# A change to a kernel

A Trainium2 kernel in raw Bass. Each change is traced through the code before it is run; then its result is given, and at the end why.

## The inputs

From the reference program:

~~~python
D_MODEL = 1024
BATCH = 1
SEQ = 256
DEPTH = 1
HEAD_DIM = 64
N_Q_HEADS = 8
N_KV_HEADS = 2
Q_PER_KV = N_Q_HEADS // N_KV_HEADS
ATTN_WIDTH = N_Q_HEADS * HEAD_DIM
KV_WIDTH = N_KV_HEADS * HEAD_DIM
WINDOW = 128
ATTN_BLOCK = WINDOW
ROPE_THETA = 10000.0
CONV_WIDTH = D_MODEL - ATTN_WIDTH
CONV_K = 3
IN_PROJ_WIDTH = ATTN_WIDTH + 2 * KV_WIDTH + 3 * CONV_WIDTH
SPLITS = (ATTN_WIDTH, ATTN_WIDTH + KV_WIDTH, ATTN_WIDTH + 2 * KV_WIDTH,
          ATTN_WIDTH + 2 * KV_WIDTH + CONV_WIDTH, ATTN_WIDTH + 2 * KV_WIDTH + 2 * CONV_WIDTH)
PEER_HEADS = 8
PEER_KEYS = 128
PEER_EXPERTS = PEER_KEYS * PEER_KEYS
PEER_TOPK = 16
PEER_QDIM = 256
PEER_HALF = PEER_QDIM // 2
PEER_CHUNK = 128
N_MOD = 6
EPS = 1e-6
NEG = -1e30
N_META = 16
S5_WIDTH = D_MODEL // 2
S5_GROUP = 16
S5_GROUPS = S5_WIDTH // S5_GROUP
S5_STATE = 64
DT_MIN = 1e-3
DT_MAX = 1e-1
M_HEADS = 4
M_DK = D_MODEL // 8
M_DV = D_MODEL // 4
M_QK_WIDTH = M_HEADS * M_DK
M_V_WIDTH = M_HEADS * M_DV
M_CHUNK = 64
def setup_inputs(seed=0):
    out = dict(first_inputs(seed))
    for name, value in second_inputs(seed + 1).items():
        if name != "x":
            out[name + "_2"] = value
    return out
def setup_inputs(seed=0):
    import zlib
    import numpy as np
    out = dict(_drawn_inputs(seed))
    spreads = {}
    factors = {'norm1_g': 6.857,
     'q_norm_g': 8.0,
     'k_norm_g': 8.0,
     'sinks': 64.0,
     'attn_out_g': 8.0,
     'conv_out_g': 8.0,
     'norm2_g': 8.0,
     'peer_wq': 3.906,
     'peer_subkeys': 3.933,
     'peer_u': 4.337,
     'peer_v': 3.873,
     'qk_conv_b_2': 8.0,
     's5_lambda_re_2': 64.0,
     's5_lambda_im_2': 58.248,
     's5_log_dt_2': 60.952,
     's5_b_re_2': 64.0,
     's5_b_im_2': 64.0,
     's5_c_re_2': 64.0,
     's5_c_im_2': 64.0,
     'm_norm_g_2': 7.803,
     'ln1_b_2': 2.681,
     'b_up_2': 4.607,
     'ln2_b_2': 2.759}
    for name, (base, spread) in spreads.items():
        noise = np.random.default_rng([zlib.crc32(name.encode()), seed]).standard_normal(out[name].shape)
        drawn = base * np.exp(spread * noise) if base else spread * noise
        out[name] = __import__('jax').numpy.asarray(drawn.astype(out[name].dtype))
    for name, factor in factors.items():
        out[name] = (out[name] * factor).astype(out[name].dtype)
    return out
~~~

## The kernel

This version passes the check below. Parts that the changes do not touch are left out, as marked.

~~~python
from contextlib import ExitStack
import math
import numpy as np
import concourse.bass as bass
from concourse import mybir
ALU = mybir.AluOpType
ACT = mybir.ActivationFunctionType
F32 = mybir.dt.float32
U32 = mybir.dt.uint32
I32 = mybir.dt.int32
X = mybir.AxisListType.X
P = 128
D = 1024
KD = D // P
SEQ = 256
TT = SEQ // P
META = 16
LEN = META + SEQ
HD = 64
NQ, NKV = 8, 2
QPK = NQ // NKV
AW = NQ * HD
QKW = (NQ + NKV) * HD
CW = D - AW
CT = CW // P
THETA = 10000.0
EPS = 1e-6
LN_EPS = 1e-5
NEG = -1e30
HEADS, KEYS, TOPK = 8, 128, 16
HP = 2 * HEADS
S5G, S5H, S5P = 32, 16, 64
SI = S5G * S5P // P
MH, DK, DV = 4, 128, 256
FF = 4 * D
ALPHA = 2.0 ** 0.25
LOWEST = -3.0e38
TWO_PI = 2.0 * math.pi
C1 = 6.28125
C2 = float(np.float32(np.round((TWO_PI - C1) * 2.0 ** 22) / 2.0 ** 22))
C3 = TWO_PI - C1 - C2
PI_IN = 3.1415925
RING = 3
CHUNK = 4096
BY_VECTOR = (2, 5, 8, 11, 14)
SUM_BANK = (0, 6)
USES = 64 // 8
GW = 12
STEPS = 8
NR = 8
ACC = 4
PACK = [("c", KD), ("conv_w", 3 * CT), ("conv_g", CT), ("b_uqk", 12), ("qk_w", 32), ("qk_b", 8),
        ("lam_re", SI), ("lam_im", SI), ("s5_d", 4), ("b_up", FF // P)]
PACK_AT, PACK_W = {}, 0
# ... lines 55 to 58 left out
def plan():
    chunks, groups = [], []
    def add(name, w, c, n, k0=0, kt=KD, gs=()):
        chunks.append((name, w, k0, kt, c, n))
        groups.append(list(gs))
    def ada(lo, hi):
        for i in range(lo, hi):
            add("ada", "ada_w", 512 * i, 512, gs=[("ada", i)])
# ... lines 67 to 95 left out
CHUNKS, GROUPS = plan()
LAST_USE = {i: gs[-1] for i, gs in enumerate(GROUPS) if gs}
LAST_WQ = max(i for i, c in enumerate(CHUNKS) if c[0] == "wq")
for _i, _nm in enumerate(("u1", "q21", "k21")):
    LAST_USE[LAST_WQ + 1 + _i] = (_nm, 3)
GROUP_NO = {}
# ... lines 102 to 104 left out
def build(nc, T, out):
    with ExitStack() as ctx:
        def sb(name, shape, dt=F32):
            return ctx.enter_context(nc.sbuf_tensor(name, shape, dt))
        def sem(name):
            return ctx.enter_context(nc.semaphore(name))
        def over(ap, axis, n):
            ap = ap.unsqueeze(axis)
            shape = list(ap.shape)
            shape[axis] = n
            return ap.broadcast_to(shape)
# ... lines 116 to 120 left out
        wk = sb("work", [P, 8704])
        G = sb("gathered", [P, GW * D])
        vec = sb("vectors", [P, 4 * D])
        pack = sb("pack", [P, PACK_W])
        ident = sb("ident", [P, P])
        ones = sb("ones", [P, P])
        mask = sb("mask", [P, 2, P])
        causal = sb("causal", [P, P])
        iota_t = sb("iota_t", [P, LEN])
        iota16 = sb("iota16", [P, TOPK])
        zeros = sb("zeros", [P, P])
        rope_t = sb("rope_t", [P, 4, TT, HD // 2])
        inv_freq = sb("inv_freq", [P, HD // 2])
        uT = sb("uT", [P, 4, LEN])
        next_idx = sb("next_idx", [P, 2 * TOPK], U32)
        next_gate = sb("next_gate", [P, 2 * TOPK])
# ... lines 137 to 150 left out
        psum = ctx.enter_context(nc.psum_tensor("psum", [P, 8, 512], F32))
        def pk(name):
            a, b = PACK_AT[name]
            return pack[:, a:b]
        crep = G[:, 0:1024].rearrange("p (k m) -> p k m", k=KD)
        qkv = G[:, 1024:2560].rearrange("p (t n) -> p t n", t=TT)
        qkr = G[:, 2560:3840].rearrange("p (t n) -> p t n", t=TT)
        S = G[:, 3840:4864].rearrange("p (j k) -> p j k", j=QPK)
# ... lines 159 to 161 left out
        attn = G[:, 7168:8192].rearrange("p (t n) -> p t n", t=TT)
        cbT = G[:, 8192:9216].rearrange("p (m n) -> p m n", m=CT)
        hp = G[:, 9216:10248].rearrange("p (m n) -> p m n", m=CT)
        cy = G[:, 10248:11272].rearrange("p (m n) -> p m n", m=CT)
        junk = wk[:, 0:1280]
        junk_a = wk[:, 1280:2304]
        rp = wk[:, 2304:3584].rearrange("p (n a b) -> p n a b", n=2, b=HD // 2)
        A1, A2, attn_g = vec[:, 0:D], vec[:, D:2 * D], vec[:, 2 * D:2 * D + AW]
        qg, kg = vec[:, 2560:2624], vec[:, 2624:2688]
        sinks = vec[:, 2688:2696]
        shift1, scale1, gate1, shift2, scale2, gate2 = (modr[:, D * i:D * (i + 1)] for i in range(6))
        qpT = wk[:, 0:4096].rearrange("p (a t) -> p a t", a=HP)
        skT = wk[:, 4096:6144].rearrange("p (a k) -> p a k", a=HP)
# ... lines 175 to 217 left out
        QW = 4 * LEN
        s5t = [wk[:, QW * i:QW * (i + 1)].rearrange("p (i n) -> p i n", i=4) for i in range(8)]
        PT = wk[:, 0:3072].rearrange("p (b h n) -> p b h n", b=3, h=MH)
# ... lines 221 to 229 left out
        turned = sem("turned")
        turn_read = sem("turn_read")
        row_full = [sem(f"row_full{i}") for i in range(NR)]
        slot_free = [sem(f"slot_free{i}") for i in range(NR)]
        S_ = {}
        def flag(name):
            if name not in S_:
                S_[name] = sem(name)
            return S_[name]
        def group_wait(eng, name, i):
            g = GROUP_NO[(name, i)]
            eng.wait_ge(bank_full[g % ACC], g // ACC + 1)
        def bank_of(name, i):
            return psum[:, GROUP_NO[(name, i)] % ACC, :]
        def read_out(ins, name, i):
            ins.then_inc(bank_free[GROUP_NO[(name, i)] % ACC], 1)
        block = ctx.enter_context(nc.Block())
        ss, sd, rs = (st[:, 2 * i:2 * i + 2] for i in range(3))
# ... lines 248 to 253 left out
        hrs = col2[:, 44:52]
        hbn = wk[:, 7168:7216].rearrange("p (a s) -> p a s", s=6)
        hmv = wk[:, 7216:7232].rearrange("p (a s) -> p a s", s=2)
        css = wk[:, 3584:3840]
        lr, th, thk, thc, mag, cosv, sinv, lbr, lbi, fr, fi, n2, ta, tb, ts_ = (
            s5c[:, i, :] for i in range(15))
        turns = []
        turns += [("h1", t, q) for t in range(TT) for q in range(2)]
        turns += [("qT", t, 0) for t in range(TT)] + [("kT", 0, 0), ("css", 0, 0)]
        for t in range(TT):
            for s in range(NKV):
                turns += [("P", t, 2 * s + b) for b in range(t + 1)]
        turns += [("m", t, 0) for t in range(TT)]
        turns += [("h2", t, q) for t in range(TT) for q in range(2)]
        turns += [("sc", t, b) for b in range(STEPS // TT) for t in range(TT)]
        turns += [("meta", 0, q) for q in range(2)]
        turns += [("h0", t, q) for t in range(TT) for q in range(2)]
        turns += [("if", c, 0) for c in range(2)] + [("bd", c, 0) for c in range(2)]
# ... lines 272 to 274 left out
        turn_no = {u: n for n, u in enumerate(turns)}
        def turn_bank(*u):
            return psum[:, 4 + turn_no[u] % 2, :]
        def turn_wait(eng, *u):
            eng.wait_ge(turned, turn_no[u] + 1)
        def turn_read_wait(eng, *u):
            eng.wait_ge(turn_read, turn_no[u] + 1)
        def read_wait(eng, name, i):
            g = GROUP_NO[(name, i)]
            eng.wait_ge(bank_free[g % ACC], g // ACC + 1)
        def tensor_rows(last):
            return [k for k in range(TOPK) if not (last and k in BY_VECTOR)]
        def tile_range(t):
            return (0 if t == 0 else META + P), META + (t + 1) * P
        def rowvec(name, lo, hi):
            return T[name][lo:hi].partition_broadcast(P)
        @block.sync
        def _(sp):
            for c, (_, w, k0, kt, col, n) in enumerate(CHUNKS):
                if c >= RING:
                    if c - RING in LAST_USE:
                        group_wait(sp, *LAST_USE[c - RING])
                    else:
                        sp.wait_ge(flag("down_used"), c - RING - (len(CHUNKS) - 8) + 1)
                dst = ring[:, c % RING, 0:kt * n].rearrange("p (k n) -> p k n", k=kt)
                src = T[w].rearrange("(k p) n -> p k n", p=P)[:, k0:k0 + kt, col:col + n]
                sp.dma_start(dst, src).then_inc(ring_full[c % RING], 16)
                if c == LAST_WQ + RING:
                    turn_read_wait(sp, "sc", TT - 1, 3)
                    for dst, name in ((ln0_g, "ln0_g_2"), (ln0_b, "ln0_b_2")):
                        sp.dma_start(dst, rowvec(name, 0, D)).then_inc(flag("in_ln0"), 16)
                    sp.dma_start(xmeta, T["meta_tokens_2"]).then_inc(flag("in_ln0"), 16)
                    sp.dma_start(bc_raw, T["s5_bc"]).then_inc(flag("in_bc"), 16)
                    for i, lo in enumerate((V0, O0, GS0, GM0)):
                        sp.dma_start(vec[:, D * i:D * (i + 1)], rowvec("b_in_2", lo, lo + D)).then_inc(
                            flag("in_bias2"), 16)
            for t in range(TT):
                sp.wait_ge(flag("fin_ready"), t + 1)
                sp.dma_start(out[t * P:(t + 1) * P, :], fin[:, t, :]).then_inc(flag("stored"), 16)
            sp.wait_ge(flag("stored"), 16 * TT)
        @block.gpsimd
        def _(pool):
            pool.memset(ident[:, :], 0.0)
            pool.memset(ones[:, :], 1.0)
            pool.memset(zeros[:, :], 0.0)
            pool.memset(mask[:, :, :], 0.0)
            pool.memset(causal[:, :], 1.0)
            pool.iota(iota_t[:, :], [[1, LEN]], base=0, channel_multiplier=0,
                      allow_small_or_imprecise_dtypes=True)
            pool.iota(iota16[:, :], [[1, TOPK]], base=0, channel_multiplier=0,
                      allow_small_or_imprecise_dtypes=True)
            for j in range(HD // 2):
                pool.memset(inv_freq[:, j:j + 1], float(np.float32(THETA) ** np.float32(-2.0 * j / HD)))
            pool.drain()
            pool.affine_select(out=ident[:, :], in_=ident[:, :], compare_op=ALU.not_equal, fill=1.0,
                               base=0, pattern=[[-1, P]], channel_multiplier=1)
            pool.affine_select(out=mask[:, 0, :], in_=mask[:, 0, :], compare_op=ALU.is_gt, fill=NEG,
                               base=0, pattern=[[1, P]], channel_multiplier=-1)
            pool.affine_select(out=mask[:, 1, :], in_=mask[:, 1, :], compare_op=ALU.is_ge, fill=NEG,
                               base=0, pattern=[[-1, P]], channel_multiplier=1)
            pool.affine_select(out=causal[:, :], in_=causal[:, :], compare_op=ALU.is_ge, fill=0.0,
                               base=0, pattern=[[1, P]], channel_multiplier=-1)
            pool.memset(eps_c, EPS)
            pool.memset(ln_eps_c, LN_EPS)
            pool.drain().then_inc(flag("consts"), 1)
            def gather_step(t, pair):
                for par in range(2):
                    for part, tab in enumerate(("peer_u", "peer_v")):
                        for k in range(TOPK):
                            at = 32 * par + TOPK * part + k
                            s = at % NR
                            if part == 0 and k == 0:
                                pool.wait_ge(flag("staged"), pair * 2 + (t * HEADS + par + 1))
                            pool.wait_ge(slot_free[s], pair * USES + (t * 4 * USES + at // NR + 1))
                            pool.sem_inc(flag("gather_cleared"), 1)
                            pool.indirect_dma_start(
                                rows[:, s, :], None, T[tab],
                                bass.IndirectOffsetOnAxis(ap=stage[:, par, k:k + 1], axis=0),
                            ).then_inc(row_full[s], 16)
            for t in range(TT):
                with pool.Fori(0, 4) as pair:
                    gather_step(t, pair)
            for t in range(3):
                for n in range(2):
                    read_wait(pool, "v2", 3 * n + t)
            pool.wait_ge(flag("in_bias2"), 64)
            pool.tensor_tensor(vtok[0:META, 0, :], vtok[0:META, 0, :], vec[0:META, 0:D], ALU.add)
            pool.tensor_tensor(vtok[:, 1:3, :], vtok[:, 1:3, :], over(vec[:, 0:D], 1, TT),
                               ALU.add).then_inc(flag("v_ready"), 1)
            for i, (nm, dst) in enumerate((("o2", otok), ("gs", gs), ("gm", gm))):
                for j in range(2 * TT):
                    read_wait(pool, nm, j)
                pool.tensor_tensor(dst, dst, over(vec[:, D * (i + 1):D * (i + 2)], 1, TT),
                                   ALU.add).then_inc(flag("gate_biased"), 1)
            pool.drain()
            pool.dma_start(m_norm, rowvec("m_norm_g_2", 0, D)).then_inc(flag("in_ln1"), 16)
            pool.dma_start(ln1_g, rowvec("ln1_g_2", 0, D)).then_inc(flag("in_ln1"), 16)
            pool.dma_start(ln1_b, rowvec("ln1_b_2", 0, D)).then_inc(flag("in_ln1"), 16)
            pool.wait_ge(flag("glu_read"), 1)
            pool.dma_start(ln2_g, rowvec("ln2_g_2", 0, D)).then_inc(flag("in_ln2"), 16)
            pool.dma_start(ln2_b, rowvec("ln2_b_2", 0, D)).then_inc(flag("in_ln2"), 16)
        @block.tensor
        def _(pe):
            used = [0]
            def begin_turn(*u):
                if turn_no[u] >= 2:
                    pe.wait_ge(turn_read, turn_no[u] - 1)
                return turn_bank(*u)
            def transpose_tile(name, t, src, rows_=P, ready=None):
                for q in range(2):
                    bank = begin_turn(name, t, q)
                    if ready and q == 0:
                        pe.wait_ge(*ready)
                    for j in range(4):
                        k = 4 * q + j
                        last = pe.transpose(bank[:, j * rows_:(j + 1) * rows_],
                                            src[:, k * P:(k + 1) * P], ident[0:rows_, 0:rows_])
                    last.then_inc(turned, 1)
            def next_chunk():
                c = used[0]
                used[0] += 1
                pe.wait_ge(ring_full[c % RING], 16 * (c // RING + 1))
                kt, n = CHUNKS[c][3], CHUNKS[c][5]
                return ring[:, c % RING, 0:kt * n].rearrange("p (k n) -> p k n", k=kt)
            def group(name, i, lhs, rhs, kt, m, n):
                g = GROUP_NO[(name, i)]
                if g >= ACC:
                    pe.wait_ge(bank_free[g % ACC], g // ACC)
                for k in range(kt):
                    last = pe.matmul(psum[0:m, g % ACC, 0:n], lhs(k), rhs(k),
                                     start=(k == 0), stop=(k == kt - 1))
                last.then_inc(bank_full[g % ACC], 1)
            def by_token(name, i, t, w, src, n=512, col=0, kt=KD, base=0, m=P):
                group(name, i, lambda k: src[:, k, base + t * P:base + t * P + m],
                      lambda k: w[:, k, col:col + n], kt, m, n)
            def by_feature(name, i, w, m, lo, hi):
                group(name, i, lambda k: w[:, k, m * P:(m + 1) * P], lambda k: featT[:, k, lo:hi],
                      KD, P, hi - lo)
            def ada(i):
                w = next_chunk()
                group("ada", i, lambda k: crep[:, k, :], lambda k: w[:, k, :], KD, P, 512)
            pe.wait_ge(flag("crep_ready"), 1)
            pe.wait_ge(flag("consts"), 1)
            for i in range(4):
                ada(i)
            def tile_by_tile(name, src, ready, products, turn=None, before=None):
                w = {}
                units = 1 if turn else 2
                def tile(t):
                    if turn:
                        turn(t)
                    else:
                        transpose_tile(name, t, src[:, t, :], ready=(flag(ready), t + 1))
                for t in range(TT):
                    if t == 0:
                        tile(0)
                        if before:
                            pe.wait_ge(flag(before), 1)
                    turn_read_wait(pe, name, t, units - 1)
                    for j, (nm, index, n) in enumerate(products):
                        if t == 0:
                            w[j] = next_chunk()
                        by_token(nm, index(t), t, w[j], featT, n=n)
                        if t == 0 and j == 0:
                            tile(1)
            def two_chunks(nm):
                return [(nm, lambda t: t, 512), (nm, lambda t: TT + t, 512)]
            def first_chunk(name, ready, nm):
                w = next_chunk()
                transpose_tile(name, 0, hbuf[:, 0, :], ready=(flag(ready), 1))
                turn_read_wait(pe, name, 0, 1)
                for t in range(TT):
                    lo, hi = t * P, (t + 1) * P
# ... lines 448 to 458 left out
                    if t == 0:
                        turn_read_wait(pe, name, 1, 1)
            tile_by_tile("h1", hbuf, "h1_ready", [("q1", lambda t: t, 512), ("kv1", lambda t: t, 256)])
            for nm in ("cb", "cc", "cu"):
                w = next_chunk()
                for m in range(4):
                    by_feature(nm, m, w, m, 0, SEQ)
            ada(4)
            ada(5)
            pe.wait_ge(flag("rope_done"), 1)
            for t in range(TT):
                bank = begin_turn("qT", t, 0)
                for j in range(QPK):
                    last = pe.transpose(bank[:, j * P:(j + 1) * P],
                                        qkr[:, t, j * P:(j + 1) * P], ident[:, :])
                last.then_inc(turned, 1)
            bank = begin_turn("kT", 0, 0)
            for t in range(TT):
                last = pe.transpose(bank[:, t * P:(t + 1) * P], qkr[:, t, AW:QKW], ident[:, :])
            last.then_inc(turned, 1)
            bank = begin_turn("css", 0, 0)
            pe.wait_ge(flag("conv_sq"), 1)
            for m in range(CT):
                last = pe.matmul(bank[:, 0:SEQ], ones[:, :], hp[:, m, 0:SEQ],
                                 start=(m == 0), stop=(m == CT - 1))
            last.then_inc(turned, 1)
            turn_read_wait(pe, "kT", 0, 0)
            unit = 0
            extra = [6, 7, 8, 9, 10, 11]
            for t in range(TT):
                nk = P * (t + 1)
                for s in range(NKV):
                    if unit:
                        pe.wait_ge(flag("O_read"), unit)
                    for j in range(QPK):
                        last = pe.matmul(psum[:, 6 + j // 2, (j % 2) * 256:(j % 2) * 256 + nk],
                                         qT[64 * s:64 * s + 64, t, j, :], kT[64 * s:64 * s + 64, 0:nk],
                                         start=True, stop=True)
                    last.then_inc(flag("S_full"), 1)
                    for _ in range(2 if unit < 2 else 1):
                        ada(extra.pop(0))
                    pe.wait_ge(flag("exp_done"), unit + 1)
                    for b in range(t + 1):
                        bank = begin_turn("P", t, 2 * s + b)
                        for j in range(QPK):
                            last = pe.transpose(bank[:, j * P:(j + 1) * P],
                                                S[:, j, b * P:(b + 1) * P], ident[:, :])
                        last.then_inc(turned, 1)
                    turn_read_wait(pe, "P", t, 2 * s + t)
                    for j in range(QPK):
                        for b in range(t + 1):
# ... lines 510 to 514 left out
            def turn_attention(t):
                bank = begin_turn("m", t, 0)
                pe.wait_ge(flag("attn_normed"), t + 1)
                for j in range(4):
                    last = pe.transpose(bank[:, j * P:(j + 1) * P], attn[:, t, j * P:(j + 1) * P],
                                        ident[:, :])
                last.then_inc(turned, 1)
            tile_by_tile("m", None, None, two_chunks("out1"), turn=turn_attention,
                         before="conv_merged")
            def score_step(b):
                for a in range(4 * b, 4 * b + 4):
                    read_wait(pe, "wq", a)
                for t in range(TT):
                    bank = begin_turn("sc", t, b)
                    for j in range(4):
                        last = pe.matmul(bank[:, j * KEYS:(j + 1) * KEYS],
                                         qpT[:, 4 * b + j, t * P:(t + 1) * P], skT[:, 4 * b + j, :],
                                         start=True, stop=True)
                    last.then_inc(turned, 1)
            first_chunk("h2", "h2_ready", "wq")
            pe.wait_ge(flag("in_sk"), 16)
# ... lines 536 to 543 left out
            def sum_step(t, pair, last=False):
                for par in range(2):
                    for j, k in enumerate(tensor_rows(last and par == 1)):
                        at = 32 * par + TOPK + k
                        s = at % NR
                        pe.wait_ge(row_full[s], pair * (16 * USES) + (t * 4 * USES + at // NR + 1) * 16)
                        pe.wait_ge(flag("diag_full"), pair * 32 + (t * 128 + 16 * par + j + 1))
                        for half in range(2):
                            mm = pe.matmul(psum[:, SUM_BANK[t] + half, :], diag[:, j % 8, :],
                                           rows[:, s, 512 * half:512 * (half + 1)],
                                           start=False, stop=False)
                            mm.then_inc((flag("diag_free"), slot_free[s])[half], 1)
            def sum_zero(t, start):
                for half in range(2):
                    mm = pe.matmul(psum[:, SUM_BANK[t] + half, :], zeros[:, :],
                                   hbuf[:, t, 512 * half:512 * (half + 1)], start=start, stop=not start)
                return mm
            in2_chunks = {}
            def tile_columns(nm, t):
                if t == 0:
                    in2_chunks[nm] = next_chunk()
                lo, hi = tile_range(t)
                for m in range(4):
                    by_feature(nm + str(t), m, in2_chunks[nm], m, lo, hi)
            pe.sem_inc(flag("diag_free"), 7)
            for t in range(TT):
# ... lines 570 to 573 left out
                else:
                    sum_step(t, 0)
                    transpose_tile("meta", 0, xmeta, rows_=META, ready=(flag("meta_ready"), 1))
                    transpose_tile("h0", 0, hbuf[:, 0, :], ready=(flag("h0_ready"), 1))
                    turn_read_wait(pe, "h0", 0, 1)
                    tile_columns("u", 0)
                    sum_step(t, 1)
# ... lines 581 to 616 left out
            def s5_out(q):
                pe.wait_ge(flag("state_ready"), q + 1)
                for i in range(4):
                    for c in range(2):
                        last = pe.matmul(psum[32 * i:32 * i + 32, 6, 0:SEQ], cd[:, c, 4 * q + i, :],
                                         s5t[4 + c][:, i, META:LEN], start=(c == 0), stop=(c == 1))
                last.then_inc(flag("y_full"), 1)
# ... lines 624 to 653 left out
            def glu(z, n, w):
                for t in range(TT):
                    by_token("glu", 4 * z + 2 * n + t, t, w, gyT, col=512 * n, kt=4)
# ... lines 657 to 678 left out
            def key_tiles(t):
                return [(b, META if b == 0 else P) for b in range(t + 2)]
            bank = begin_turn("den", 0, 0)
            for t in range(TT):
                for h in range(MH):
                    for b, nr in key_tiles(t):
                        last = pe.matmul(bank[:, MH * t + h:MH * t + h + 1],
                                         PT[0:nr, b, h, t * P:(t + 1) * P], ones[0:nr, 0:1],
                                         start=(b == 0), stop=(b == t + 1))
            last.then_inc(turned, 1)
            n = 0
            for t in range(TT):
# ... lines 691 to 727 left out
        def _(act):
            def load(dst, src, name):
                act.dma_start(dst, src).then_inc(flag(name), 16)
# ... lines 731 to 740 left out
            def root(dst, src, n, eps, name):
                act.activation(dst, src, ACT.Sqrt, scale=1.0 / n, bias=eps).then_inc(flag(name), 1)
            def row_root(src, t, scratch, n, name):
                act.activation(scratch, src, ACT.Square, accum_out=ss[:, t:t + 1])
                act.drain()
                root(sd[:, t:t + 1], ss[:, t:t + 1], n, eps_c, name)
                act.drain()
            act.wait_ge(flag("in_x"), 16)
            act.wait_ge(flag("consts"), 1)
            for t in range(TT):
                row_root(xres[:, t, :], t, junk_a, D, "n1_sd")
            act.wait_ge(flag("rope_reduced"), 1)
            act.activation(rope_t[:, 0:2, :, :], rope_t[:, 0:2, :, :], ACT.Sin).then_inc(
                flag("rope_tab"), 1)
            def read_turn(dst, src, *u, func=None, **kw):
                turn_wait(act, *u)
                ins = act.activation(dst, src, func, **kw) if func else act.copy(dst, src)
                ins.then_inc(turn_read, 1)
            def to_features(name, t, lo, width=P):
                for q in range(2):
                    src = turn_bank(name, t, q)[:, 0:4 * width].rearrange("p (j n) -> p j n", j=4)
                    read_turn(featT[:, 4 * q:4 * q + 4, lo:lo + width], src, name, t, q)
            def read_group(dst, name, i, n=512, m=P, func=None, **kw):
                group_wait(act, name, i)
                src = bank_of(name, i)[0:m, 0:n]
                ins = act.activation(dst, src, func, **kw) if func else act.copy(dst, src)
                read_out(ins, name, i)
# ... lines 768 to 780 left out
            for m in range(CT):
                read_group(cbT[:, m, :], "cb", m, n=SEQ)
            for m in range(CT):
                read_group(hp[:, m, 2:2 + SEQ], "cc", m, n=SEQ)
            act.wait_ge(flag("qk_ss"), 1)
            root(qrs, qss, HD, eps_c, "qk_sd")
            for t in range(TT):
                src = turn_bank("qT", t, 0).rearrange("p (j n) -> p j n", j=QPK)
                read_turn(qT[:, t, :, :], src, "qT", t, 0)
            read_turn(kT, turn_bank("kT", 0, 0)[:, 0:SEQ], "kT", 0, 0)
            read_turn(css, turn_bank("css", 0, 0)[:, 0:SEQ], "css", 0, 0, func=ACT.Sqrt,
                      scale=1.0 / CW, bias=eps_c)
            def read_attention(t):
                src = turn_bank("m", t, 0).rearrange("p (j n) -> p j n", j=4)
                read_turn(featT[:, 0:4, t * P:(t + 1) * P], src, "m", t, 0)
            unit = 0
            for t in range(TT):
                nk = P * (t + 1)
                for s in range(NKV):
                    act.wait_ge(flag("S_shifted"), unit + 1)
                    act.activation(S[:, :, 0:nk], S[:, :, 0:nk], ACT.Exp)
                    act.activation(esink, esink, ACT.Exp).then_inc(flag("exp_done"), 1)
                    for b in range(t + 1):
                        src = turn_bank("P", t, 2 * s + b).rearrange("p (j n) -> p j n", j=QPK)
                        read_turn(pT[:, b, :, :], src, "P", t, 2 * s + b)
                    unit += 1
# ... lines 807 to 815 left out
            def read_scores(b):
                for t in range(TT):
                    m = 4 * t + b
                    read_turn(sc[:, 512 * m:512 * (m + 1)], turn_bank("sc", t, b), "sc", t, b)
            def stage_first(m):
                act.wait_ge(flag("routed"), m + 1)
                act.copy(stage[:, 0, :], next_idx[:, 0:TOPK]).then_inc(flag("staged"), 1)
            for a in range(HP):
                read_group(qpT[:, a, :], "wq", a, n=SEQ)
# ... lines 825 to 834 left out
            def turn_tables():
                act.wait_ge(flag("turn_args"), 1)
                act.activation(turn_a, turn_ang_a, ACT.Sin)
                act.activation(turn_b[0], turn_ang_b[:, 0, :, :], ACT.Sin)
                act.activation(turn_b[1], turn_ang_b[:, 1, :, :], ACT.Sin).then_inc(flag("turn_tab"), 1)
            def expert_step(t, pair, more, between=None):
                h = pair * 2 + t * HEADS
                for par in range(2):
# ... lines 843 to 845 left out
                    if par == 0:
                        act.copy(stage[:, 1, :], next_idx[:, TOPK:2 * TOPK]).then_inc(flag("staged"), 1)
                    act.wait_ge(flag("wgt_ready"), h + (par + 1))
                    for j, k in enumerate(tensor_rows(par == 1 and not more)):
# ... lines 850 to 857 left out
                    if par == 1 and more:
                        stage_first(pair + (4 * t + 1))
            def ln_root(t, name, rows_=P, at=None):
                act.wait_ge(flag(name + "_var"), t + 1)
                at = t if at is None else at
                act.activation(sd[0:rows_, t:t + 1], mv[0:rows_, at, 1:2], ACT.Sqrt,
                               bias=ln_eps_c[0:rows_, :]).then_inc(flag(name + "_sd"), 1)
            def read_columns(nm, t, m):
                lo, hi = tile_range(t)
                if nm == "u":
                    dst = uT[:, m, lo:hi]
                else:
                    dst = qk_in[:, (0 if nm == "q2" else 4) + m, 3 + lo:3 + hi]
                at = 4 * ("u", "q2", "k2").index(nm) + m
                group_wait(act, nm + str(t), m)
                read_out(act.activation(dst, bank_of(nm + str(t), m)[:, 0:hi - lo], ACT.Identity,
                                        bias=pk("b_uqk")[:, at:at + 1]), nm + str(t), m)
# ... lines 875 to 911 left out
            def s5_read(q):
                if q:
                    act.wait_ge(flag("state_ready"), q)
                for i in range(4):
                    for c in range(2):
                        act.wait_ge(flag("bu_full"), 8 * q + 2 * i + c + 1)
                        act.copy(s5t[6 + c][:, i, :], psum[:, 6 + c, 0:LEN]).then_inc(flag("bu_read"), 1)
            def gelu_y(q):
                act.wait_ge(flag("y_read"), q + 1)
                act.activation(gyT[:, q, :], gyT[:, q, :], ACT.Gelu_apprx_tanh).then_inc(
                    flag("gy_ready"), 1)
            def read_tokens(name, dst):
                for n in range(2):
                    for t in range(TT):
                        read_group(dst[:, t, 512 * n:512 * (n + 1)], name, TT * n + t)
# ... lines 927 to 963 left out
            def read_glu(z):
                for n in range(2):
                    for t in range(TT):
                        dst = (xres, tmp2)[z][:, t, 512 * n:512 * (n + 1)]
                        read_group(dst, "glu", 4 * z + 2 * n + t, func=(None, ACT.Sigmoid)[z])
# ... lines 969 to 988 left out
        def _(dve):
            def tt(o, a, b, op):
                return dve.tensor_tensor(o, a, b, op)
            def ts(o, a, s1, s2=None, op0=ALU.mult, op1=None):
                if op1 is None:
                    return dve.tensor_scalar(o, a, s1, None, op0)
                return dve.tensor_scalar(o, a, s1, s2, op0, op1)
            def stt(o, a, s, b, op0=ALU.mult, op1=ALU.add):
                return dve.scalar_tensor_tensor(out=o, in0=a, scalar=s, in1=b, op0=op0, op1=op1)
            def reduced_rest(dst, k_f, quarter=0):
                stt(dst, k_f, -C2, dst)
                dve.drain()
                stt(dst, k_f, -C3, dst)
                dve.drain()
                ts(dst, dst, 0.5 * math.pi * quarter, PI_IN, ALU.add, ALU.min)
                dve.drain()
                return ts(dst, dst, -PI_IN, None, ALU.max)
            def reduce_angle(dst, ang, k_i, k_f, quarter=0):
                ts(k_i, ang, 1.0 / TWO_PI, 0.25 * quarter, ALU.mult, ALU.add)
                dve.drain()
                dve.tensor_copy(k_f, k_i)
                dve.drain()
                stt(dst, k_f, -C1, ang)
                dve.drain()
                return reduced_rest(dst, k_f, quarter)
            def inverse_root(name, t, rows_=P):
                dve.wait_ge(flag(name + "_sd"), t + 1)
                dve.reciprocal(rs[0:rows_, t:t + 1], sd[0:rows_, t:t + 1])
                dve.drain()
# ... lines 1018 to 1032 left out
            def add_mod(i):
                group_wait(dve, "ada", i)
                if i == 0:
                    dve.wait_ge(flag("in_mod"), 16)
                if i == 4:
                    dve.wait_ge(flag("in_mod2"), 16)
                sl = modr[:, 512 * i:512 * (i + 1)]
                read_out(tt(sl, sl, bank_of("ada", i), ALU.add), "ada", i)
# ... lines 1041 to 1050 left out
            def modulated(t, gain, shift, name):
                stt(hbuf[:, t, :], xres[:, t, :], rs[:, t:t + 1], gain, ALU.mult, ALU.mult)
                dve.drain()
                tt(hbuf[:, t, :], hbuf[:, t, :], shift, ALU.add).then_inc(flag(name), 1)
# ... lines 1055 to 1096 left out
            for m in range(CT):
                read_wait(dve, "cc", m)
                read_wait(dve, "cb", m)
                group_wait(dve, "cu", m)
                sl = hp[:, m, 2:2 + SEQ]
                read_out(tt(sl, sl, bank_of("cu", m)[:, 0:SEQ], ALU.mult), "cu", m)
# ... lines 1103 to 1116 left out
            def merge_convolution():
                turn_read_wait(dve, "css", 0, 0)
                dve.reciprocal(css, css)
                dve.drain()
                for m in range(CT):
                    last = stt(featT[:, CT + m, 0:SEQ], cy[:, m, :], pk("conv_g")[:, m:m + 1], css,
                               ALU.mult, ALU.mult)
                last.then_inc(flag("conv_merged"), 1)
            def attention_norm(t):
                inverse_root("at", t)
                if t == 0:
                    dve.wait_ge(flag("in_vec2"), 32)
                stt(attn[:, t, :], attn[:, t, :], rs[:, t:t + 1], attn_g, ALU.mult,
                    ALU.mult).then_inc(flag("attn_normed"), 1)
            unit = 0
            extra = [6, 7, 8, 9, 10, 11]
            for t in range(TT):
                nk = P * (t + 1)
                mk = mask[:, 1 - t:2, :].rearrange("p b k -> p (b k)")
                for s in range(NKV):
                    dve.wait_ge(flag("S_full"), unit + 1)
                    sp4 = psum[:, 6:8, :].rearrange("p b (j k) -> p (b j) k", j=2)[:, :, 0:nk]
                    Sv = S[:, :, 0:nk]
# ... lines 1140 to 1144 left out
                    dve.drain()
                    tt(esink, sinks[:, 4 * s:4 * s + 4], rmax, ALU.subtract)
                    tt(Sv, Sv, over(rmax, 2, nk), ALU.subtract).then_inc(flag("S_shifted"), 1)
                    if unit == 2:
                        merge_convolution()
                        attention_norm(0)
                    for _ in range(2 if unit < 2 else 1):
                        add_mod(extra.pop(0))
                    dve.wait_ge(flag("exp_done"), unit + 1)
                    dve.tensor_reduce(den4, Sv, X, ALU.add)
                    dve.drain()
                    tt(den4, den4, esink, ALU.add)
                    dve.drain()
                    dve.reciprocal(den4, den4)
                    dve.drain()
                    dve.wait_ge(flag("O_full"), unit + 1)
                    tt(attn[:, t, 256 * s:256 * s + 256].rearrange("p (j d) -> p j d", j=QPK),
                       psum[:, 6, 0:256].rearrange("p (j d) -> p j d", j=QPK),
                       over(den4, 2, HD), ALU.mult).then_inc(flag("O_read"), 1)
                    turn_read_wait(dve, "P", t, 2 * s + t)
                    unit += 1
                dve.drain().then_inc(flag("attn_done"), 1)
            attention_norm(1)
            stt(A2, scale2, 1.0, A2, ALU.add, ALU.mult)
            for t in range(TT):
                for n in range(2):
                    i = TT * n + t
                    group_wait(dve, "out1", i)
                    part = junk[:, 512 * (i % 2):512 * (i % 2 + 1)]
                    read_out(tt(part, bank_of("out1", i), gate1[:, 512 * n:512 * (n + 1)], ALU.mult),
# ... lines 1175 to 1183 left out
            def top16(src, v, i_):
                n = range(len(src))
                for lo in (0, 8):
                    for a in n:
                        dve.max(v[a][:, lo:lo + 8], src[a])
                    dve.drain()
                    for a in n:
                        dve.max_index(i_[a][:, lo:lo + 8], v[a][:, lo:lo + 8], src[a])
                    if lo == 0:
                        for a in n:
                            dve.match_replace(src[a], v[a][:, 0:8], src[a], LOWEST)
                    dve.drain()
# ... lines 1196 to 1211 left out
            def route_numbers(m):
# ... lines 1213 to 1235 left out
                dve.drain().then_inc(flag("routed"), 1)
            def expert_step(t, pair, next_m=None, first_turn=None, between=None):
                for par in range(2):
                    for k in range(TOPK):
# ... lines 1240 to 1263 left out
            def variance(src, t, name, rows_=P, at=None):
                at = t if at is None else at
                if src is not None:
                    for half in range(2):
                        dve.bn_stats(bn[0:rows_, t, half, :], src[:, 512 * half:512 * (half + 1)])
                dve.drain()
                dve.bn_aggr(mv[0:rows_, at, :], bn[0:rows_, t, :, :]).then_inc(flag(name + "_var"), 1)
            def normalise(dst, src, t, g, b, name, ready=None, rows_=P, at=None):
                at = t if at is None else at
                dve.drain()
                stt(dst, src, mv[0:rows_, at, 0:1], g, ALU.subtract, ALU.mult)
                inverse_root(name, t, rows_)
                last = stt(dst, dst, rs[0:rows_, t:t + 1], b)
                if ready:
                    last.then_inc(flag(ready), 1)
            def second_input(t):
                dve.wait_ge(flag("peer_summed"), t + 1)
                for half in range(2):
                    sl = slice(512 * half, 512 * (half + 1))
                    tt(peer_out[:, sl], psum[:, SUM_BANK[t] + half, :], gate2[:, sl], ALU.mult)
                dve.drain()
                tt(xres[:, t, :], xres[:, t, :], peer_out, ALU.add)
                dve.drain()
                variance(xres[:, t, :], t, "l0")
                normalise(hbuf[:, t, :], xres[:, t, :], t, ln0_g, ln0_b, "l0", "h0_ready")
# ... lines 1289 to 1400 left out
                def prod(o, ca, cb):
                    tt(o.rearrange("p i (a b) -> p i a b", b=16), over(turn_a[:, ca, r, :], 3, 16),
                       over(turn_b[cb][:, r, :], 2, 17), ALU.mult)
# ... lines 1404 to 1439 left out
            def s5_y(q):
                dve.wait_ge(flag("y_full"), q + 1)
                stt(gyT[:, q, :], uT[:, q, META:LEN], pk("s5_d")[:, q:q + 1],
                    psum[:, 6, 0:SEQ]).then_inc(flag("y_read"), 1)
# ... lines 1444 to 1558 left out
            def residual(src, t, half):
                sl = slice(512 * half, 512 * (half + 1))
                last = stt(xres[:, t, sl], hbuf[:, t, sl], ALPHA, src)
                dve.drain()
                dve.bn_stats(bn[:, t, half, :], xres[:, t, sl])
                return last
# ... lines 1565 to 1584 left out
def kernel(**inputs):
    import concourse.bacc as _bacc
    from concourse.bass_utils import run_bass_kernel_spmd as _run
    A = {n: np.ascontiguousarray(a) for n, a in inputs.items()}
    def cols(v, n):
        return v.reshape(n, P).T
    def state(a):
        return np.moveaxis(a.reshape((SI, P) + a.shape[2:]), 0, 1)
# ... lines 1593 to 1626 left out
    for n, a in host.items():
        a = np.ascontiguousarray(a)
        arrays[f"in_{n}_dram"] = a
        T[n] = nc.dram_tensor(f"in_{n}_dram", a.shape, mybir.dt.from_np(a.dtype),
                              kind="ExternalInput").ap()
    out = nc.dram_tensor("out_0_dram", (SEQ, D), F32, kind="ExternalOutput").ap()
# ... lines 1633 to 1636 left out
~~~

## The check

Each version is built for the chip and then run in the instruction-level simulator with its race detector on. The run must end, and the outputs must be finite and agree with the reference within bounds. A version can fail by a data race, a semaphore race, a deadlock, NaN or inf, wrong values, a read of memory that it has not written, or a refusal by the build. The simulator fills memory that was never written with NaN and refuses most reads of bytes that still belong to an earlier tile.

## Change 1, to the kernel above

~~~diff
--- before.py
+++ after.py
@@ -35,6 +35,7 @@
 FF = 4 * D
 ALPHA = 2.0 ** 0.25
 LOWEST = -3.0e38
+UNIT_ADA = ((6, 7), (8, 9), (10,), (11,))
 TWO_PI = 2.0 * math.pi
 C1 = 6.28125
 C2 = float(np.float32(np.round((TWO_PI - C1) * 2.0 ** 22) / 2.0 ** 22))
@@ -127,6 +128,7 @@
         mask = sb("mask", [P, 2, P])
         causal = sb("causal", [P, P])
         iota_t = sb("iota_t", [P, LEN])
+        quarter_rows = sb("quarter_rows", [P, P])
         iota16 = sb("iota16", [P, TOPK])
         zeros = sb("zeros", [P, P])
         rope_t = sb("rope_t", [P, 4, TT, HD // 2])
@@ -165,6 +167,7 @@
         cy = G[:, 10248:11272].rearrange("p (m n) -> p m n", m=CT)
         junk = wk[:, 0:1280]
         junk_a = wk[:, 1280:2304]
+        ada_part = wk[:, 6144:7168].rearrange("p (s n) -> p s n", s=2)
         rp = wk[:, 2304:3584].rearrange("p (n a b) -> p n a b", n=2, b=HD // 2)
         A1, A2, attn_g = vec[:, 0:D], vec[:, D:2 * D], vec[:, 2 * D:2 * D + AW]
         qg, kg = vec[:, 2560:2624], vec[:, 2624:2688]
@@ -257,11 +260,13 @@
         css = wk[:, 3584:3840]
         lr, th, thk, thc, mag, cosv, sinv, lbr, lbi, fr, fi, n2, ta, tb, ts_ = (
             s5c[:, i, :] for i in range(15))
-        turns = []
+        turns = [("ada", i, 0) for i in range(4)]
         turns += [("h1", t, q) for t in range(TT) for q in range(2)]
+        turns += [("ada", i, 0) for i in (4, 5)]
         turns += [("qT", t, 0) for t in range(TT)] + [("kT", 0, 0), ("css", 0, 0)]
         for t in range(TT):
             for s in range(NKV):
+                turns += [("ada", i, 0) for i in UNIT_ADA[NKV * t + s]]
                 turns += [("P", t, 2 * s + b) for b in range(t + 1)]
         turns += [("m", t, 0) for t in range(TT)]
         turns += [("h2", t, q) for t in range(TT) for q in range(2)]
@@ -292,7 +297,10 @@
         def _(sp):
             for c, (_, w, k0, kt, col, n) in enumerate(CHUNKS):
                 if c >= RING:
-                    if c - RING in LAST_USE:
+                    name, i = LAST_USE.get(c - RING, ("down", 0))
+                    if name == "ada":
+                        turn_wait(sp, "ada", i, 0)
+                    elif c - RING in LAST_USE:
                         group_wait(sp, *LAST_USE[c - RING])
                     else:
                         sp.wait_ge(flag("down_used"), c - RING - (len(CHUNKS) - 8) + 1)
@@ -319,6 +327,7 @@
             pool.memset(zeros[:, :], 0.0)
             pool.memset(mask[:, :, :], 0.0)
             pool.memset(causal[:, :], 1.0)
+            pool.memset(quarter_rows[:, :], 0.0)
             pool.iota(iota_t[:, :], [[1, LEN]], base=0, channel_multiplier=0,
                       allow_small_or_imprecise_dtypes=True)
             pool.iota(iota16[:, :], [[1, TOPK]], base=0, channel_multiplier=0,
@@ -334,6 +343,10 @@
                                base=0, pattern=[[-1, P]], channel_multiplier=1)
             pool.affine_select(out=causal[:, :], in_=causal[:, :], compare_op=ALU.is_ge, fill=0.0,
                                base=0, pattern=[[1, P]], channel_multiplier=-1)
+            for j in range(4):
+                pool.drain()
+                pool.memset(quarter_rows[32 * j:32 * j + 1, :], 1.0)
+            pool.drain()
             pool.memset(eps_c, EPS)
             pool.memset(ln_eps_c, LN_EPS)
             pool.drain().then_inc(flag("consts"), 1)
@@ -412,11 +425,22 @@
                       KD, P, hi - lo)
             def ada(i):
                 w = next_chunk()
-                group("ada", i, lambda k: crep[:, k, :], lambda k: w[:, k, :], KD, P, 512)
+                bank = begin_turn("ada", i, 0)
+                for j in range(4):
+                    for c in range(2):
+                        last = pe.matmul(bank[32 * j:32 * j + 32, :], crep[:, 2 * j + c, 0:32],
+                                         w[:, 2 * j + c, :], start=(c == 0), stop=(c == 1))
+                last.then_inc(turned, 1)
+            def ada_sum(i):
+                turn_read_wait(pe, "ada", i, 0)
+                group("ada", i, lambda k: quarter_rows[:, :], lambda k: ada_part[:, i % 2, :], 1, P, 512)
             pe.wait_ge(flag("crep_ready"), 1)
             pe.wait_ge(flag("consts"), 1)
-            for i in range(4):
+            ada(0)
+            for i in range(1, 4):
                 ada(i)
+                ada_sum(i - 1)
+            ada_sum(3)
             def tile_by_tile(name, src, ready, products, turn=None, before=None):
                 w = {}
                 units = 1 if turn else 2
@@ -465,6 +489,8 @@
                     by_feature(nm, m, w, m, 0, SEQ)
             ada(4)
             ada(5)
+            ada_sum(4)
+            ada_sum(5)
             pe.wait_ge(flag("rope_done"), 1)
             for t in range(TT):
                 bank = begin_turn("qT", t, 0)
@@ -484,7 +510,6 @@
             last.then_inc(turned, 1)
             turn_read_wait(pe, "kT", 0, 0)
             unit = 0
-            extra = [6, 7, 8, 9, 10, 11]
             for t in range(TT):
                 nk = P * (t + 1)
                 for s in range(NKV):
@@ -495,8 +520,10 @@
                                          qT[64 * s:64 * s + 64, t, j, :], kT[64 * s:64 * s + 64, 0:nk],
                                          start=True, stop=True)
                     last.then_inc(flag("S_full"), 1)
-                    for _ in range(2 if unit < 2 else 1):
-                        ada(extra.pop(0))
+                    for i in UNIT_ADA[unit]:
+                        ada(i)
+                    for i in UNIT_ADA[unit]:
+                        ada_sum(i)
                     pe.wait_ge(flag("exp_done"), unit + 1)
                     for b in range(t + 1):
                         bank = begin_turn("P", t, 2 * s + b)
@@ -745,6 +772,14 @@
                 act.drain()
                 root(sd[:, t:t + 1], ss[:, t:t + 1], n, eps_c, name)
                 act.drain()
+            def read_turn(dst, src, *u, func=None, **kw):
+                turn_wait(act, *u)
+                ins = act.activation(dst, src, func, **kw) if func else act.copy(dst, src)
+                ins.then_inc(turn_read, 1)
+            def read_ada(i):
+                if i >= 2:
+                    group_wait(act, "ada", i - 2)
+                read_turn(ada_part[:, i % 2, :], turn_bank("ada", i, 0), "ada", i, 0)
             act.wait_ge(flag("in_x"), 16)
             act.wait_ge(flag("consts"), 1)
             for t in range(TT):
@@ -752,10 +787,8 @@
             act.wait_ge(flag("rope_reduced"), 1)
             act.activation(rope_t[:, 0:2, :, :], rope_t[:, 0:2, :, :], ACT.Sin).then_inc(
                 flag("rope_tab"), 1)
-            def read_turn(dst, src, *u, func=None, **kw):
-                turn_wait(act, *u)
-                ins = act.activation(dst, src, func, **kw) if func else act.copy(dst, src)
-                ins.then_inc(turn_read, 1)
+            for i in range(4):
+                read_ada(i)
             def to_features(name, t, lo, width=P):
                 for q in range(2):
                     src = turn_bank(name, t, q)[:, 0:4 * width].rearrange("p (j n) -> p j n", j=4)
@@ -784,6 +817,8 @@
                 read_group(hp[:, m, 2:2 + SEQ], "cc", m, n=SEQ)
             act.wait_ge(flag("qk_ss"), 1)
             root(qrs, qss, HD, eps_c, "qk_sd")
+            read_ada(4)
+            read_ada(5)
             for t in range(TT):
                 src = turn_bank("qT", t, 0).rearrange("p (j n) -> p j n", j=QPK)
                 read_turn(qT[:, t, :, :], src, "qT", t, 0)
@@ -797,6 +832,8 @@
             for t in range(TT):
                 nk = P * (t + 1)
                 for s in range(NKV):
+                    for i in UNIT_ADA[unit]:
+                        read_ada(i)
                     act.wait_ge(flag("S_shifted"), unit + 1)
                     act.activation(S[:, :, 0:nk], S[:, :, 0:nk], ACT.Exp)
                     act.activation(esink, esink, ACT.Exp).then_inc(flag("exp_done"), 1)
@@ -1129,7 +1166,6 @@
                 stt(attn[:, t, :], attn[:, t, :], rs[:, t:t + 1], attn_g, ALU.mult,
                     ALU.mult).then_inc(flag("attn_normed"), 1)
             unit = 0
-            extra = [6, 7, 8, 9, 10, 11]
             for t in range(TT):
                 nk = P * (t + 1)
                 mk = mask[:, 1 - t:2, :].rearrange("p b k -> p (b k)")
@@ -1148,8 +1184,8 @@
                     if unit == 2:
                         merge_convolution()
                         attention_norm(0)
-                    for _ in range(2 if unit < 2 else 1):
-                        add_mod(extra.pop(0))
+                    for i in UNIT_ADA[unit]:
+                        add_mod(i)
                     dve.wait_ge(flag("exp_done"), unit + 1)
                     dve.tensor_reduce(den4, Sv, X, ALU.add)
                     dve.drain()
~~~

### Trace

1. Hunks in order.
   - `UNIT_ADA` is a new module constant.
   - `quarter_rows` is a new SBUF tensor [P, P], 512 bytes per partition.
   - `ada_part` is a view of `wk[:, 6144:7168]` with two slots of 512.
   - `turns` gains 12 `ada` units, on PSUM banks 4 and 5.
   - sync: an `ada` ring slot is now released by `turned` instead of `bank_full`.
   - Pool: zeros `quarter_rows`, then sets four single rows to one.
   - Tensor: `ada` becomes eight 32-column matmuls into a turn bank; `ada_sum` makes the old group from `ada_part`; call order changes and `extra` goes.
   - Scalar: `read_turn` moves up; `read_ada` is added in three places.
   - Vector: `extra` is replaced by `UNIT_ADA`.

2. Is the arithmetic the same? In `ada`, j runs 0..3 and c runs 0..1, so k = 2j+c covers 0..7 once each. Quadrant j of the turn bank receives the sum over k = 2j, 2j+1 of `crep[:, k, 0:32]`ᵀ times `w[:, k, :]`. `crep` is used in the old code as a stationary operand giving the same row on every output partition, so its first 32 columns give 32 equal rows. `quarter_rows` holds ones in rows 0, 32, 64 and 96, so the second matmul gives every output partition row 0 + row 32 + row 64 + row 96, the full sum over k. The other rows are multiplied by zero and are finite, since all four quadrants are written. The values match.

3. Are the 32-column matmuls legal, and do their start flags interfere? Outputs start at partitions 0, 32, 64 and 96, each [32, 512] in one bank. The Trainium skill's PSUM page says `first_mm` clears the bank only on the quadrants written, and that groups in different quadrants are independent. Each quadrant's c=0 starts and c=1 adds. K is 128 throughout, so no two row tiles write one bank. The `turned` increment sits on the eighth matmul; the TensorE page says matmuls complete in program order, so the count means all eight landed.

4. Who writes `quarter_rows` before PE reads it? Pool does `pool.memset(quarter_rows[:, :], 0.0)`, a drain, the selects, then for each j a drain and `memset(quarter_rows[32 * j:32 * j + 1, :], 1.0)`. Start partitions are 0, 32, 64 and 96. Zeros precede ones across drains, and `pool.drain().then_inc(flag("consts"), 1)` follows. PE waits for `consts` before `ada(0)`. Ordered.

5. Turn numbers by hand: ada 0..3 are 0..3; h1 is 4..7; ada 4, 5 are 8, 9; qT 10, 11; kT 12; css 13; ada 6, 7 are 14, 15; P 16; ada 8, 9 are 17, 18; P 19; ada 10 is 20; P 21, 22; ada 11 is 23; P 24, 25. PE's issue order is the same: `ada(4)`, `ada(5)` precede qT, and each unit's ada precede its P. ACT's reads are in the same order: `read_ada(4)`, `read_ada(5)` before the qT loop, `read_ada` before each unit's P reads. So `turn_read` counts name the right turns. The added total, 12, is even, so later turns keep their banks.

6. First trips. PE: ada(0) in bank 4, ada(1) in bank 5, then `ada_sum(0)` waits `turn_read` >= 1. ACT `read_ada(0)` waits `turned` >= 1 and copies to slot 0. Next ada(2) waits `turn_read` >= 1. `ada_sum(1)` waits 2. ACT's `read_ada(2)` waits for group ada 0, issued before ada(2), so slot 0 is no longer being read. `ada_sum(3)` waits `turn_read` >= 4; `read_ada(3)` needs group ada 1, already issued. No cycle among these two queues. Group banks are g 0..3, so no `bank_free` wait occurs.

7. Can ACT reach `read_ada(0)`? It first waits `flag("rope_reduced")`. If the Vector engine called `add_mod(0)` before raising that flag, a cycle would form: add_mod(0) → ada_sum(0) → read_ada(0) → rope_reduced. The Vector lines holding both are left out, so this order is not visible and is not guessed at. ACT's earlier `n1_sd` roots do not need `ada`.

8. Middle trip: ada(5), turn 9, waits `turn_read` >= 8, the last h1 read, which precedes the first `by_token` products of the second tile. `ada_sum(4)` waits 9, so ACT must pass `wait_ge(flag("qk_ss"), 1)` and the root. The root only writes `qrs`; the rope on Vector can then proceed. A cycle through `qk_ss` would need `add_mod(4)` ahead of it on Vector; the lines holding both are left out. The cb and cc reads stand before `read_ada(4)` on ACT, so the `cu` groups and Vector's cu loop do not depend on it.

9. Unit 0: ada(6), turn 14, waits `turn_read` >= 13; PE has already waited for kT. ada(7) waits 14, the css read, which ACT makes before its unit loop. `ada_sum(6)` waits 15; ACT's `read_ada(6)` needs group ada 4, already issued. ACT then waits `S_shifted`, which Vector raises before `add_mod(6)`. PE waits `exp_done` last. Unit 1: ada(9), turn 18, waits 17, the P read of unit 0, done by ACT before unit 1. The chain is open-ended.

10. Unit 2 is the odd one: Vector runs `merge_convolution` and `attention_norm(0)` before `add_mod(10)`. `css` was read in turn 13. `at_sd` comes from ACT in lines left out (807 to 815), after the t=0 units and not after `read_ada(11)` as far as the printed order shows. Unit 3: ada(11), turn 23, waits 22, already met by `turn_read_wait(pe, "P", t, 2 * s + t)` partly and by ACT's P reads.

11. Ring release. `name, i = LAST_USE.get(...)` unpacks tuples such as ("ada", 3) or ("u1", 3); the fallback "down" goes to the `down_used` branch. `turn_wait(sp, "ada", i, 0)` waits for the last matmul reading `w`. `ada_sum` reads `ada_part`, not the ring. The later rebinding of `name` is inside the loop body after use.

12. Does `ada_part` collide? Printed views in use through attention end at 3840 (`css`) or, for `skT`, 6144; `hbn` starts at 7168. Lines 175 to 217 are left out, so another view of 6144..7168 cannot be excluded. Later printed users (`s5t`) come long after `add_mod(11)`, which waits for the last `ada_sum`.

13. PSUM engines: ACT reads bank 4 or 5 after `turned`; PE rewrites it only after `begin_turn`'s wait. `add_mod` still reads group banks 0..3 under `group_wait`, and `read_out` still frees them. The operand `ada_part` is fp32 SBUF with N = 512, one bank. Space growth is small.

14. Weighing: no printed line gives a fault. The riskiest new access is the rewrite of an `ada_part` slot, closed by `group_wait(act, "ada", i - 2)`. The remaining doubt is a deadlock through Vector's hidden order around `rope_reduced` and `qk_ss`. The forecast is a pass.

Verdict before the run: it passes the check (chance of passing: 83 in 100).

### Result

The version passed the check. It also gave the right result on a Trainium2 chip.

## Why change 1 passed

A near version failed with a data race:

~~~text
RaceCondition: Serialization hazard (Pool instruction with Q7 core 2 writing SBUF partitions 32-47 then Pool instruction with Q7 core 0 writing SBUF partitions 32-47): the earlier instruction is Pool instruction #49 and engine Pool is only synchronized with Pool instructions through #45 when the current instruction issues; two Q7 cores both reading, or both writing, the same 16 SBUF partitions at the same time can corrupt data and hang the Pool engine (seen on trn2 hardware). Make the Pool engine wait for the earlier instruction's completion before it issues the current one.
Earlier instruction:
[cut]
~~~

From that version to this one:

~~~diff
--- before.py
+++ after.py
@@ -345,5 +345,7 @@
                                base=0, pattern=[[1, P]], channel_multiplier=-1)
             for j in range(4):
+                pool.drain()
                 pool.memset(quarter_rows[32 * j:32 * j + 1, :], 1.0)
+            pool.drain()
             pool.memset(eps_c, EPS)
             pool.memset(ln_eps_c, LN_EPS)
~~~

The easiest place to break is Pool's setup. By the settled Pool rule, Q7 cores are counted from the operand's start partition. Core 2 therefore serves partitions 32-47 of a full-height operand, while `pool.memset(quarter_rows[32 * j:32 * j + 1, :], 1.0)` with j = 1 lets core 0 write there. The message states that two cores writing the same 16 partitions at once can corrupt data and hang Pool, as seen on trn2. The GPSIMD page adds that consecutive Pool instructions are no barrier between cores.

The near version lacked both new drains. Its message names core 2, then core 0, on partitions 32-47, with Pool synchronized only through #45 and the earlier instruction at #49. Four `affine_select` calls follow the older drain, so the pair is likely the `causal` select and the j = 1 memset; the message does not name the lines. The zeroing of `quarter_rows` stands before that older drain, so it is likely not the culprit.

Here `pool.drain()` at the head of each trip makes the selects finish before the single-row memsets. The drain after the loop holds back `pool.memset(eps_c, EPS)`, whose core 6 would likely meet core 0's write at partition 96; the drains inside the loop have already closed the writes at 0, 32 and 64. A version lacking only one of the two drains was not run. This version also gave the right result on a chip.

The trace in hindsight. Step 4 came nearest: it named the drain before each single-row memset, but not the drain after the loop. It closed zeros before ones, which the older drain already ordered, and Pool before PE, and did not name the two-core hazard from the selects or from `eps_c`.

Step 10 is false where it says the wait for 22 is "already met by `turn_read_wait(pe, "P", t, 2 * s + t)` partly". In unit 2 that call covers turn 22 and waits for 23, so it meets 22 wholly.

Steps 7, 8, 10 and 12 rested on left-out lines; step 6's "Group banks are g 0..3" rests on the partly unseen plan. The result settles the doubted deadlock around `rope_reduced` and `qk_ss` and the possible overlap of `ada_part` for this program.

To carry over. When a change adds a Pool instruction that starts at a partition other than 0, recount its Q7 cores from that start and check for a drain or wait against the neighbouring Pool instructions on the same 16 partitions, even when they touch other tensors.
